# A change to a kernel

A Trainium2 kernel in raw Bass. Each change is traced through the code before it is run; then its result is given, and at the end why.

## The inputs

From the reference program:

~~~python
D_MODEL = 1024
BATCH = 1
SEQ = 256
DEPTH = 2
N_EVEN = (DEPTH + 1) // 2
N_ODD = DEPTH // 2
NORM_EPS = 1e-6
SSD_HEAD_DIM = 64
SSD_HEADS = 16
SSD_GROUPS = 2
SSD_HEADS_PER_GROUP = SSD_HEADS // SSD_GROUPS
SSD_STATE = 128
SSD_CHUNK = 128
CONV_WIDTH = 4
D_SSM = SSD_HEADS * SSD_HEAD_DIM
CONV_DIM = D_SSM + 2 * SSD_GROUPS * SSD_STATE
GLA_HEADS = 4
GLA_KEY_DIM = D_MODEL // 2
GLA_VAL_DIM = D_MODEL
GLA_HEAD_K = GLA_KEY_DIM // GLA_HEADS
GLA_HEAD_V = GLA_VAL_DIM // GLA_HEADS
GLA_GATE_RANK = 16
GLA_GATE_NORM = 16.0
GLA_CHUNK = 64
IN_SIZES = (D_SSM, CONV_DIM, SSD_HEADS, GLA_KEY_DIM, GLA_KEY_DIM, GLA_VAL_DIM, GLA_VAL_DIM, GLA_GATE_RANK)
IN_COLS = sum(IN_SIZES)
MIX_WIDTH = D_SSM + GLA_VAL_DIM
MLA_HEADS = 16
MLA_NOPE = 64
MLA_ROPE = 32
MLA_V = 64
MLA_Q_RANK = 384
MLA_KV_RANK = 256
ROPE_THETA = 10000.0
ATTN_BLOCK = 128
FFN_HIDDEN = -(-(8 * D_MODEL) // (3 * 256)) * 256
N_RET_HEADS = 4
RET_HEAD_DIM = 128
RET_WIDTH = N_RET_HEADS * RET_HEAD_DIM
def setup_inputs(seed=0):
    out = dict(first_inputs(seed))
    for name, value in second_inputs(seed + 1).items():
        if name != "x":
            out[name + "_2"] = value
    return out
def setup_inputs(seed=0):
    import zlib
    import numpy as np
    out = dict(_drawn_inputs(seed))
    spreads = {}
    factors = {'ssd_norm': 3.811,
     'gla_gk_b': 2.731,
     'gla_norm': 6.016,
     'mix_norm_odd': 8.0,
     'q_lora_norm': 8.0,
     'kv_lora_norm': 8.0,
     'q_nope_norm': 8.0,
     'q_rope_norm': 8.0,
     'k_nope_norm': 8.0,
     'k_rope_norm': 8.0,
     'ffn_norm': 2.72,
     'ret_norm_g_2': 31.237,
     'pool_scale_2': 22.693,
     'conv_b_pw1_2': 31.591,
     'conv_b_dw_2': 46.308,
     'conv_ln_g_2': 108.736,
     'conv_ln_b_2': 200.0,
     'conv_b_pw2_2': 200.0,
     'mixer_norm_g_2': 2.877,
     'ffn_norm_g_2': 8.0}
    for name, (base, spread) in spreads.items():
        noise = np.random.default_rng([zlib.crc32(name.encode()), seed]).standard_normal(out[name].shape)
        drawn = base * np.exp(spread * noise) if base else spread * noise
        out[name] = jnp.asarray(drawn.astype(out[name].dtype))
    for name, factor in factors.items():
        out[name] = (out[name] * factor).astype(out[name].dtype)
    return out
~~~

## The kernel

This version passes the check below. Parts that the changes do not touch are left out, as marked.

~~~python
from contextlib import ExitStack
import numpy as np
import concourse.bass as bass
from concourse import mybir
F32 = mybir.dt.float32
F32R = mybir.dt.float32r
I32 = mybir.dt.int32
U32 = mybir.dt.uint32
ALU = mybir.AluOpType
ACT = mybir.ActivationFunctionType
AX = mybir.AxisListType.X
P = 128
EPS = 1e-6
NR = 3
NH = 3
CH = 2048
# ... lines 17 to 26 left out
NCOL = _at
C0 = {"ident": (0, 128), "U": (128, 128), "gmask": (256, 128), "reset": (384, 256), "ones": (640, 128),
# ... lines 29 to 34 left out
def weight_plan():
    plan = [("w_in_s", 0, 8, 0, 32)]
    def stationary(w, c0, n):
        return [(w, 0, 8, c0 + 256 * j, 256) for j in range(n // 256)]
    def moving(w, c0, n):
        return [(w, 4 * k, 4, c0 + 512 * j, 512) for j in range(n // 512) for k in range(2)]
    def rows(w, n):
# ... lines 42 to 54 left out
    plan += rows("w_out", 8)[4:] + rows("w_out", 8)[:4] + ffn("0")
# ... lines 56 to 58 left out
    plan += rows("w_o", 4) + ffn("1")
    plan += moving("ret_w_in", 0, 1536) + moving("ret_w_in", 2048, 512) + moving("ret_w_in", 1536, 512) + rows("mix_w_out", 4)[2:] + rows("mix_w_out", 4)[:2] + ffn("2")
    plan += stationary("pw1", 0, 2048)
    plan += rows("pw2", 4) + ffn("3")
# ... lines 63 to 72 left out
STAGES = ("ssd", "ffn0", "mla", "ffn1", "ret", "ffn2", "conf", "ffn3", "end")
# ... lines 74 to 77 left out
PLACE = {n: i for i, n in enumerate(RING)}
ORDER = []
for _n in RING:
# ... lines 81 to 87 stand in the diff
        self.value = {}
        self.again()
    def again(self):
        self.count = {}
        self.latest = {}
    def sig(self, key, *names, by=1):
        n = self.count.get(key, 0) + by
        self.count[key] = n
        for name in names:
            self.value[name] = (self.sems[key], n)
        self.latest[key.split(".")[0]] = (self.sems[key], n)
        return self.sems[key], by
    def at(self, name):
        return self.value.get(name, (None, 0))
    def last(self, engine):
        return self.latest[engine]
class Dry:
    def skip(self, *args, **kw):
# ... lines 106 to 116 left out
    def take(self, name, bank=None, keep=False):
# ... lines 118 to 122 left out
        gone = self.tenant.get(bank)
# ... lines 124 to 130 left out
        self.arena, self.at = arena, 0
# ... lines 132 to 136 left out
def cut(ap, a, b=None):
    if b is None:
        return ap.rearrange("p (a b) -> p a b", a=a)
    return ap.rearrange("p (a b c) -> p a b c", a=a, b=b)
def bc(ap, shape, axis):
    return ap.unsqueeze(axis).to_broadcast(shape)
def f32(ap):
    return ap.bitcast(F32)
class SsdTiles:
    def __init__(self, arena):
        room = Room(arena)
        self.xbc = room(12 * 259, 12)
        self.xs = room(2048, 2)
        self.bt = room(256, 2)
        self.zs, self.gs, self.v = room(2048, 2), room(2048, 2), room(2048, 2)
        self.q, self.k, self.X, self.U = (room(1024) for _ in range(4))
        self.kend = room(1024, 2)
        self.S = room(1536, 2, 3)
        self.sT = room(1024)
        self.xdte = room(1024)
# ... lines 157 to 162 stand in the diff
        a = 12 * 259 + 2304 + 2048
        self.acc = cut(arena[:, a:a + 3072], 12)
        self.xdt = cut(arena[:, 0:2048], 2)
        (self.dtr, self.nabs, self.u, self.w1, self.lw, self.dm, self.e0, self.dt, self.a, self.ea, self.acol,
         self.eac, self.dec) = [small[:, 32 * i:32 * i + 32] for i in range(13)]
class FfnTiles:
    def __init__(self, arena):
        self.gr, self.ur = arena[:, 0:512], arena[:, 512:1024]
        self.sg = cut(arena[:, 1024:2048], 2)
        self.hh = cut(arena[:, 2048:3072], 2)
        self.dg, self.rb = arena[:, 3072:3328], arena[:, 3328:3584]
        self.rb2 = bc(self.rb, [P, 2, 256], 1)
class MlaTiles:
    def __init__(self, arena):
        room = Room(arena)
        self.c1 = room(NC1)
# ... lines 179 to 191 left out
        self.maskadd = self.c1[:, 0:256]
        self.cos, self.sin = cut(self.c1[:, 256:288], 2), cut(self.c1[:, 288:320], 2)
        self.cosq, self.sinq = room(64, 2), room(64, 2)
        self.swap = self.o[:, 0, :].rearrange("p (t h e) -> p t h e", t=2, h=16)
class RetTiles:
    def __init__(self, arena):
        room = Room(arena)
        self.c2 = room(NC2)
# ... lines 200 to 205 left out
        self.pw = room(512)
        self.yT = room(1024, 4)
        self.cs, self.sn = room(128, 2), room(128, 2)
# ... lines 209 to 213 left out
    def cst(self, name):
        a, n = C2[name]
        return self.c2[:, a:a + n]
# ... lines 217 to 225 left out
class ConfTiles:
    def __init__(self, arena):
# ... lines 228 to 238 left out
        self.rows = arena[:, LOSS_AT + CH:LOSS_AT + CH + 1024]
SSD_UNITS = [(c, g, hh) for c in range(2) for g in range(2) for hh in range(2)]
MLA_BLOCKS = [("q", 0, 16, 32, 64), ("q", 0, 8, 64, 0), ("q", 8, 8, 64, 0), ("k", 0, 8, 64, 0), ("k", 8, 8, 64, 0),
              ("v", 0, 8, 64, 0), ("v", 8, 8, 64, 0)]
MLA_ROUNDS = [x for h in range(0, 16, 4) for x in ((0, h, 4), (1, h, 2), (1, h + 2, 2))]
# ... lines 244 to 250 stand in the diff
            return ctx.enter_context(nc.sbuf_tensor(name, shape, dt))
        raw = sb("raw", [P, NR, CH])
        whi = sb("whi", [P, NH, CH], F32R)
# ... lines 254 to 257 left out
        cols = sb("cols", [P, NCOL])
        c0 = sb("c0", [P, NC0])
        st = sb("st", [P, 256])
        arena_at = nc.sbuf_base
        arena = sb("arena", [P, 24720])
        ahead = nc.alloc_sbuf_tensor_at("ahead", [P, 13312], F32R, offset=arena_at + 4 * 7808)
        early, a = {}, 0
        for n in EARLY:
            w = PLAN[n][2] * PLAN[n][4]
            early[n] = [ahead[:, a + i * w:a + i * w + w] for i in range(2)]
            a += 2 * w
# ... lines 269 to 275 stand in the diff
        ssd, ffn, mla, ret, conf = (T(arena) for T in (SsdTiles, FfnTiles, MlaTiles, RetTiles, ConfTiles))
        final_g = arena[:, 6144:7168]
        final_x = cut(arena[:, 4096:6144], 2)
        ones = c0[:, C0["ones"][0]:C0["ones"][0] + 128]
        ident = c0[:, 0:128]
        UM = c0[:, C0["U"][0]:C0["U"][0] + 128]
        gmask = c0[:, C0["gmask"][0]:C0["gmask"][0] + 128].bitcast(U32)
        reset = c0[:, C0["reset"][0]:C0["reset"][0] + 256]
        mhalf = st[:, 128:129]
        eps = c0[:, C0["eps"][0]:C0["eps"][0] + 1]
        sc = 96.0 ** -0.5
        mx, sums = st[:, 32:64], st[:, 64:96]
        def col(name, i=0, n=1, parts=P):
            if name == "gains":
                return raw[:, 0, 256 + i:257 + i]
            a = COLS[name][0] + i
            return cols[0:parts, a:a + n]
        def width(n):
            return PLAN[abs(n)][2] * PLAN[abs(n)][4]
        def bank(name):
            return banks[spots.get(name, 0)]
        def half(c):
            return slice(512 * c, 512 * c + 512)
        def xname(s, t, c):
            return f"x{s}.{t}{c}" if s else f"in.x{t}"
        def raw_part(n):
            return raw[:, LOAD[n] % NR, 0:width(n)]
# ... lines 303 to 311 left out
        def sp_load(e, name, dst, src):
            e.dma_start(dst, src).then_inc(*sig(f"sp.{name}", f"in.{name}", by=16))
        def sp_program(e):
            for t in range(2):
                sp_load(e, f"x{t}", xt[:, t, :], d_x[0, t * P:(t + 1) * P, :])
            e.dma_start(raw[:, 0, 0:384], d_ws[0, :, 0:384]).then_inc(*sig("sp.raw0", "raw0", by=16))
            sp_load(e, "half1", raw[:, 1, 0:1024], d_ws[1, :, 0:1024])
            e.dma_start(raw[:, 1, 1024:2048], d_ws[1, :, 1024:2048]).then_inc(*sig("sp.raw1", "raw1", by=16))
            e.dma_start(raw[:, 2, 0:width(2)], d_ws[2, :, 0:width(2)]).then_inc(*sig("sp.raw2", "raw2", by=16))
            sp_load(e, "cols", cols[:, :], d_cols)
# ... lines 322 to 327 stand in the diff
                if n == CHUNK["ret_w_in", 0] + 4:
                    e.wait_ge(*at("x4.11"))
                    sp_load(e, "c2", ret.c2[:, :], d_c2)
                    sp_load(e, "pw", ret.pw, d_poolw)
                    sp_load(e, "pos", ret.pi, d_pos)
                if n == CHUNK["pw2", 2]:
                    e.wait_ge(*at("tp3.m"))
                    sp_load(e, DIAG_LOADS[3], conf.diag[:, 0:DIAG_TAPS, :], d_diag[3].rearrange("p (a b) -> p a b", a=DIAG_TAPS))
                    e.wait_ge(*at(f"done{CHUNK['pw1', 4]}"))
                    sp_load(e, "rows", conf.rows, d_rows[:, 0:1024])
                for i in range(DIAG_SLOTS):
                    if n == CHUNK["gate2", 3 + i]:
                        if i == 0:
                            e.wait_ge(*at("x5.11"))
                        sp_load(e, DIAG_LOADS[i], conf.diag[:, DIAG_TAPS * i:DIAG_TAPS * i + DIAG_TAPS, :],
                                d_diag[i].rearrange("p (a b) -> p a b", a=DIAG_TAPS))
                if n == CHUNK["gate3", 6] + 4:
                    e.wait_ge(*at("x7.11"))
                    sp_load(e, "fg", final_g, d_rows[:, 1024:2048])
                old = ORDER[p - NR]
# ... lines 348 to 353 left out
                e.dma_start(raw[:, p % NR, 0:width(n)], d_ws[abs(n), :, 0:width(n)]).then_inc(
                    *sig(f"sp.raw{p % NR}", f"raw{n}", by=16))
            for t, c in ((0, 0), (0, 1), (1, 0), (1, 1)):
                e.wait_ge(*at(f"end.{t}{c}"))
                e.dma_start(d_out[0, t * P:(t + 1) * P, half(c)], final_x[:, t, half(c)]).then_inc(
                    *sig("sp.out", "out", by=16))
            e.wait_ge(*at("out"))
        def pe_program(e):
            ring = Ring(spots)
            def claim(name, b=None, keep=False):
                b, gone = ring.take(name, b, keep)
                if gone:
                    e.wait_ge(*at(gone))
                return banks[b]
# ... lines 368 to 379 left out
            def tr(out, a):
                k = a.shape[0]
                return e.transpose(out, a, ident[0:k, 0:k])
# ... lines 383 to 391 left out
            def paired(key, n, names, spot, done, mid=None):
                e.wait_ge(*at(f"hi{n}"))
                wh, wl = (cut(part, PLAN[n][2]) for part in split_parts(n))
                for i in range(2):
                    if mid and i == 1:
                        mid()
                    b = claim(names[i], spot + i)
                    fs = slice(128 * i, 128 * i + 128)
# ... lines 400 to 448 left out
            def opened(key, n, names, done, s):
                wh, wl = weights(n)
                for k0 in (0, 4):
                    for i in range(2):
# ... lines 453 to 455 left out
                        for k in range(k0, k0 + 4):
                            fs = slice(128 * i, 128 * i + 128)
# ... lines 458 to 465 left out
            def turn_slots(key, name, srcs, count, ready, spot=None):
                for j in range(0, count, 2):
                    b = claim(f"{name}.{j // 2}", spot)
# ... lines 469 to 475 left out
            def ssd_stage():
                key, T = "pe.ssd", ssd
                e.wait_ge(*at("zeros"))
                for _ in range(8):
                    e.matmul(banks[7][:, 0:256], T.M[:, 0, 0:128], T.M[:, 0, 0:256], start=True, stop=True)
                e.wait_ge(*at("in.ident"))
                bs = [claim(f"xT0.{i}") for i in range(4)]
                for t in range(2):
                    for j in range(8):
# ... lines 485 to 487 left out
                        m = tr(bs[j // 2][:, o:o + 128], T.zs[:, t, 128 * j:128 * j + 128])
                        if t and j % 2:
                            m.then_inc(*sig(key, f"xT0.{j // 2}"))
# ... lines 491 to 496 left out
                def turn_xs(t, c):
                    b = claim(f"xs{t}{c}")
                    e.wait_ge(*at("conv2"))
# ... lines 500 to 519 stand in the diff
                        claim(f"Y{c}{g}", keep=True)
                    yb = bank(f"Y{c}{g}")
                    e.wait_ge(*at(f"masked{n}"))
                    for i in range(4):
                        h = 8 * g + 4 * hh + i
                        m = e.matmul(yb[:, 64 * (4 * hh + i):64 * (4 * hh + i) + 64],
                                     T.M[:, n % 3, 128 * i:128 * i + 128], T.xdt[:, c, 64 * h:64 * h + 64],
                                     start=True, stop=True)
                    m.then_inc(*sig(key, f"y{n}"))
                    if hh == 0:
                        return
                    gsl = half(g)
                    if c == 0:
                        b = claim(f"pv{g}")
                        e.wait_ge(*at("bt"))
                        e.matmul(b[:, :], T.bt[:, g, :], T.xdte[:, gsl], start=True,
                                 stop=True).then_inc(*sig(key, f"pvm{g}"))
                    else:
                        b = claim(f"off{g}")
                        e.wait_ge(*at("pv1"))
                        e.matmul(b[:, :], T.xbc[:, 10 + g, 131:259], T.pv[:, g, :], start=True,
                                 stop=True).then_inc(*sig(key, f"off{g}"))
                    ring.kept.discard(spots[f"Y{c}{g}"])
# ... lines 543 to 549 left out
                def scores():
                    for t in range(2):
                        b = claim(f"sc{t}")
                        e.wait_ge(*at("kinv"))
                        for h in range(4):
                            sl = slice(256 * h + 128 * t, 256 * h + 128 * t + 128)
                            m = e.matmul(b[:, 128 * h:128 * h + 128], T.k[:, sl], T.q[:, sl], start=True, stop=True)
                        m.then_inc(*sig(key, f"sc{t}"))
                def states(h):
                    vs = slice(256 * h, 256 * h + 256)
# ... lines 560 to 563 left out
                    for c in (0, 2, 1):
                        rows = slice(64 * (c % 2), 64 * (c % 2) + 64)
                        m = e.matmul(bb[c % 2][:, 256 * (c // 2):256 * (c // 2) + 256],
                                     T.kend[rows, c // 2, 128 * h:128 * h + 128], T.v[rows, c // 2, vs], start=True,
                                     stop=True)
                    m.then_inc(*sig(key, f"st{h}"))
                def head(h, spot=None):
                    vs = slice(256 * h, 256 * h + 256)
                    s_ = T.S[:, h % 2]
                    b = claim(f"o{h}", spot)
# ... lines 574 to 584 left out
                for j in range(6):
                    stationary(key, 1 + j, claim(f"cv{j}"), f"cv{j}")
                    if j == 0:
                        b = claim("glT")
                        e.wait_ge(*at("gl"))
                        for t in range(2):
                            m = tr(b[:, 32 * t:32 * t + 32], T.glT[0:32, 128 * t:128 * t + 128])
                        m.then_inc(*sig(key, "glT"))
                    if j == 2:
                        gb = [claim("gk0"), claim("gk1")]
                        e.wait_ge(*at("in.w2"))
                        for h in range(4):
                            m = e.matmul(gb[h // 2][:, 256 * (h % 2):256 * (h % 2) + 256],
                                         T.w2[0:16, 128 * h:128 * h + 128], T.glT[0:16, :], start=True, stop=True)
                        m.then_inc(*sig(key, "gk"))
                    if j == 4:
# ... lines 601 to 607 stand in the diff
                        turn_xs(0, 0)
                        turn_xs(0, 1)
                    if i == 3:
# ... lines 611 to 613 left out
                        for g in range(2):
                            m = tr(b[:, 128 * g:128 * g + 128], T.xbc[:, 8 + g, 3:131])
                        m.then_inc(*sig(key, "btT"))
# ... lines 617 to 625 stand in the diff
                    turn_slots(key, f"ot{j}", lambda t, i: src[:, t, 128 * (kt + i):128 * (kt + i) + 128], 2,
                               f"yg{j}" if j < 4 else ("ys" if j == 4 else None), j if j < 2 else None)
                for c in range(4):
                    bs = [claim(f"gz{c}.{t}") for t in range(2)]
                    moving(key, 15 + 2 * c, bs, 512, 0)
# ... lines 631 to 637 stand in the diff
                        states(0)
                    elif c == 2:
                        states(2)
                        head(1)
                    else:
                        head(3, 5)
                        turn(0)
                    moving(key, 16 + 2 * c, bs, 512, 4, f"gzm{c}")
# ... lines 646 to 657 stand in the diff
                turn(1)
                bs = open_out(0)
                ring.over = (0, 1, 2, 3)
# ... lines 661 to 688 left out
            def mla_stage():
# ... lines 690 to 699 left out
                def project(bi):
                    kind, h0, nh, d, o0 = MLA_BLOCKS[bi]
                    kk, base = (3, 0) if kind == "q" else (2, 3)
                    n = CHUNK["w_uq", bi] if kind == "q" else CHUNK["w_ukv", (bi - 3) // 2]
                    wh, wl = weights(n)
                    cc = 512 if bi in (4, 6) else 0
                    for t in range(2):
                        b = claim(f"pj{bi}.{t}")
                        for k in range(kk):
                            if bi in (0, 3) and t == 0:
                                e.wait_ge(*at(f"kvlo{k}" if kind == "k" else f"cqlo{k}"))
# ... lines 711 to 713 left out
                        fin = t == 1 and (kind == "q" or bi in (4, 6))
# ... lines 715 to 740 left out
                def mix(i):
# ... lines 742 to 747 left out
                    for h in range(nh):
                        if h % (nh // 2) == 0:
                            e.wait_ge(*at(f"cp{i}.{h // (nh // 2)}" if i % 2 else f"cp{i}"))
                        hh = 4 * t + (h0 + h) % 4
                        for kt in range(t + 1):
                            pp = 128 * (h * (t + 1) + kt)
                            m = e.matmul(ob[:, 64 * hh:64 * hh + 64], T.PT[i % 2][:, pp:pp + 128],
# ... lines 755 to 796 left out
            def ret_stage():
# ... lines 798 to 852 left out
                def pooled():
                    e.wait_ge(*at("in.pw"))
                    for i in range(4):
# ... lines 856 to 860 left out
                        if i % 2:
                            m.then_inc(*sig(key, f"pw.{i // 2}"))
# ... lines 863 to 992 left out
        def act_program(e):
            def hi(n):
                if n >= len(PLAN):
                    return
                e.wait_ge(*at(f"raw{n}"))
# ... lines 998 to 1004 left out
            def squares(key, s, t, c, spot):
                e.wait_ge(*at(xname(s, t, c)))
                i = 2 * t + c
                run(key, f"sq{s}.{t}{c}", banks[spot][:, :], xt[:, t, half(c)], ACT.Square, scale=1.0 / 32.0,
# ... lines 1009 to 1033 left out
            def ssd_stage():
                key, T = "act.ssd", ssd
                e.dma_start(ident, d_c0[:, 0:128]).then_inc(*sig("act.ident", "in.ident", by=16))
                for t in range(2):
                    squares(key, 0, t, 0, 2 * t)
                for t in range(2):
                    e.wait_ge(*at(f"r0.{t}"))
                    run(key, f"xn{t}0", T.zs[:, t, 0:384], xt[:, t, 0:384], ACT.Copy, scale=st[:, 4 + t:5 + t])
# ... lines 1042 to 1044 left out
                e.activation(whi[:, 1, 1024:2048], raw[:, 1, 1024:2048], ACT.Copy).then_inc(*sig("act.hi", "hi1.b"))
                e.wait_ge(*at("in.cols"))
                hi(2)
                def exps(n):
                    e.wait_ge(*at(f"d{n}"))
                    run(key, f"e{n}", T.M[:, n % 3, :], T.M[:, n % 3, :], ACT.Exp)
# ... lines 1051 to 1062 left out
                for j in range(6):
# ... lines 1064 to 1068 left out
                    run(key, None, T.xbc[:, 2 * j:2 * j + 2, 3:259], cut(b[:, :], 2), ACT.Copy)
# ... lines 1070 to 1078 left out
                    if j == 2:
                        e.wait_ge(*at("w1"))
                        run(key, "lw", T.lw, T.w1, ACT.Ln)
                        e.wait_ge(*at("gk"))
                        for h in range(4):
                            run(key, f"X{h}", T.X[:, 256 * h:256 * h + 256],
                                bank(f"gk{h // 2}")[:, 256 * (h % 2):256 * (h % 2) + 256], ACT.Identity,
                                bias=col("gk_b", h))
                        tally.value["gk0.gone"], tally.value["gk1.gone"] = at("X1"), at("X3")
                    if j == 4:
                        e.wait_ge(*at("U0"))
                        run(key, "U1", T.U, T.U, ACT.Exp)
# ... lines 1091 to 1096 stand in the diff
                    hi(9 + i)
                    e.wait_ge(*at(f"kq{i}"))
                    run(key, f"kq{i}.gone", dst[:, half(i % 2)], bank(f"kq{i}")[:, :], ACT.Copy)
                    if i < 2:
                        e.wait_ge(*at("conv"))
                        for j in ((0,), (1, 2))[i]:
                            run(key, f"conv{j}", T.xbc[:, 4 * j:4 * j + 4, 3:259], T.acc[:, 4 * j:4 * j + 4, :],
# ... lines 1104 to 1136 left out
                for c in range(4):
# ... lines 1138 to 1152 left out
                    for t in range(2):
                        dst = T.gs if c < 2 else T.zs
# ... lines 1155 to 1164 left out
                for c in range(2):
                    for g in range(2):
                        i = 8 + 2 * c + g
                        e.wait_ge(*at(f"zy{c}{g}"))
                        run(key, "zsq", T.xs[:, c, half(g)], T.zs[:, c, half(g)], ACT.Square, accum_out=st[:, i:i + 1])
# ... lines 1170 to 1461 left out
        def dve_program(e):
            def own():
                e.wait_ge(*last("dve"))
            def lo(n, a=0, b=None):
# ... lines 1466 to 1470 left out
                e.tensor_tensor(l[:, a:b], raw_part(n)[:, a:b], f32(h[:, a:b]), ALU.subtract).then_inc(
# ... lines 1472 to 1474 left out
            def ts(key, names, out, a, s1, op0, s2=None, op1=None):
                if op1 is None:
                    e.tensor_scalar(out, a, s1, None, op0).then_inc(*sig(key, *names))
                else:
                    e.tensor_scalar(out, a, s1, s2, op0, op1).then_inc(*sig(key, *names))
            def stt(key, names, out, a, s, b, op0, op1):
                e.scalar_tensor_tensor(out=out, in0=a, scalar=s, in1=b, op0=op0, op1=op1).then_inc(*sig(key, *names))
            def copy(key, names, out, a):
                e.tensor_copy(out, a).then_inc(*sig(key, *names))
# ... lines 1484 to 1489 left out
            def fill_x(key, s, gname, g0, part=range(8)):
                for k in part:
                    i, j = k // 2, k % 2
                    e.wait_ge(*at(f"xhi{s}.{2 * i + 1}"))
                    stt(key, [f"xlo{s}.{k}"] + ([f"xT{s}.{i}.gone"] if j else []), alo[:, k, :],
                        bank(f"xT{s}.{i}")[:, 256 * j:256 * j + 256], col(gname, g0 + k), f32(ahi[:, k, :]), ALU.mult,
                        ALU.subtract)
            def fill(key, turned, slots, his, los, gains):
                for j, slot in enumerate(slots):
# ... lines 1499 to 1501 left out
                    if gains[j] is None:
                        tt(key, names, alo[:, slot, :], src, f32(ahi[:, slot, :]), ALU.subtract)
                    else:
                        stt(key, names, alo[:, slot, :], src, gains[j], f32(ahi[:, slot, :]), ALU.mult, ALU.subtract)
# ... lines 1506 to 1525 left out
            def ssd_stage():
                key, T = "dve.ssd", ssd
                e.memset(T.M[:, 0, 0:256], 0.0).then_inc(*sig(key, "zeros"))
                for t in range(2):
                    e.wait_ge(*at(f"in.x{t}"))
                    i = 2 * t + 1
                    e.scalar_tensor_tensor(out=T.M[:, 1 + t, 0:512], in0=xt[:, t, 512:1024], scalar=1.0 / 1024.0,
# ... lines 1533 to 1536 left out
                for t in range(2):
                    e.wait_ge(*at(f"r0.{t}"))
                    ts(key, [f"xn{t}1"], T.zs[:, t, 384:1024], xt[:, t, 384:1024], st[:, 4 + t:5 + t], ALU.mult)
                fill_x(key, 0, "gains", 0)
                e.wait_ge(*at("hi1.b"))
                for a, x in ((1024, "lo1.b"), (1536, "lo1.d")):
                    tt(key, [x], wlo[:, 1, a:a + 512], raw[:, 1, a:a + 512], f32(whi[:, 1, a:a + 512]), ALU.subtract)
                e.wait_ge(*at("in.cols"))
                lo(2)
                e.wait_ge(*at("in.c0"))
                e.wait_ge(*at("small"))
                copy(key, ["gl", "small.gone"], T.glT[0:32, :], bank("small")[0:32, 0:256])
                def conv(j):
                    for w in range(3):
                        for ft in (2 * j, 2 * j + 1):
                            e.wait_ge(*at(f"cvd{ft}" if w else f"acc{ft}"))
                            stt(key, ["conv", f"cvd{ft}"], T.acc[:, ft, :], T.xbc[:, ft, w:w + 256],
# ... lines 1554 to 1567 stand in the diff
                    if hh == 0:
                        e.wait_ge(*at(f"cb{c}{g}"))
                        own()
                        tt(key, [f"cb{c}{g}.gone"], T.cb4, bank(f"cb{c}{g}")[:, 0:128], UM, ALU.mult)
                    e.wait_ge(*at(f"e{n}"))
                    own()
                    if c == 0:
                        w = slice(512 * g + 256 * hh, 512 * g + 256 * hh + 256)
                        tt(key, [], cut(T.xdte[:, w], 4), cut(T.xdt[:, 0, w], 4),
                           cut(m, 4)[:, :, 127:128].to_broadcast([P, 4, 64]), ALU.mult)
# ... lines 1578 to 1593 left out
                def states(h):
# ... lines 1595 to 1599 left out
                    copy(key, [], s_[:, 0, :], bank(f"stA{h}")[:, 0:256])
                    own()
                    stt(key, [f"stB{h}.gone"], s_[:, 1, :], s_[:, 0, :], T.dec[:, 4 * h + 1:4 * h + 2],
                        bank(f"stB{h}")[:, 0:256], ALU.mult, ALU.add)
                    own()
                    stt(key, [f"S{h}", f"stA{h}.gone"], s_[:, 2, :], s_[:, 1, :], T.dec[:, 4 * h + 2:4 * h + 3],
                        bank(f"stA{h}")[:, 256:512], ALU.mult, ALU.add)
                def head(h):
                    vs = slice(256 * h, 256 * h + 256)
                    e.wait_ge(*at(f"rh{h}"))
                    e.wait_ge(*at("gz1.1.gone"))
                    for t in range(2):
                        i = 12 + 2 * h + t
                        stt(key, [f"yg{h}", f"o{h}.gone"], T.gs[:, t, vs], bank(f"o{h}")[:, 256 * t:256 * t + 256],
                            st[:, i:i + 1], T.gs[:, t, vs], ALU.mult, ALU.mult)
                for j in range(6):
                    lo(3 + j)
                    conv(j)
                    if j == 0:
                        e.wait_ge(*at("glT"))
                        for t in range(2):
                            tt(key, ["glT.gone"], T.dtr[:, 16 * t:16 * t + 16], bank("glT")[:, 32 * t + 16:32 * t + 32],
# ... lines 1622 to 1624 left out
                    if j == 1:
                        e.wait_ge(*at("u"))
                        ts(key, ["w1"], T.w1, T.u, 1.0, ALU.add)
                        own()
                        ts(key, [], T.dm, T.w1, 1.0, ALU.subtract)
                        own()
                        ts(key, [], T.e0, T.dm, 0.0, ALU.is_equal)
# ... lines 1632 to 1648 left out
                            ALU.mult)
                    if j == 3:
                        e.wait_ge(*at("X3"))
# ... lines 1652 to 1658 stand in the diff
                        ts(key, ["U2"], T.U, T.U, 1.0, ALU.add)
                    if j == 5:
                        e.wait_ge(*at("U3"))
                        own()
                        tt(key, [], T.U, T.X, T.U, ALU.subtract)
                for i in range(4):
                    lo(9 + i)
                    if i == 0:
                        own()
                        for h in range(4):
                            hs = slice(256 * h, 256 * h + 256)
# ... lines 1670 to 1680 left out
                decays(0)
                lo(14)
                masked(0)
                decays(1)
                e.wait_ge(*at("g1"))
                copy(key, [], T.dec[:, 0:16], cut(T.U, 16)[:, :, 63])
# ... lines 1687 to 1689 left out
                tt(key, ["Uend"], cut(T.U, 16), cut(T.X, 16)[:, :, 63:64].to_broadcast([P, 16, 64]), cut(T.X, 16),
                   ALU.subtract)
                lo(15)
                masked(1)
                decays(2)
# ... lines 1695 to 1697 left out
                decays(3)
# ... lines 1699 to 1705 left out
                decays(4)
# ... lines 1707 to 1709 left out
                decays(5)
# ... lines 1711 to 1718 left out
                decays(6)
# ... lines 1720 to 1723 left out
                decays(7)
# ... lines 1725 to 1745 left out
                for c in range(2):
                    for g in range(2):
                        tt(key, [f"zy{c}{g}"], T.zs[:, c, half(g)], T.zs[:, c, half(g)], T.xs[:, c, half(g)], ALU.mult)
                e.wait_ge(*at("rz"))
                for c in range(2):
                    for g in range(2):
                        i = 8 + 2 * c + g
                        ts(key, ["ys"], T.zs[:, c, half(g)], T.zs[:, c, half(g)], st[:, i:i + 1], ALU.mult)
# ... lines 1754 to 1757 left out
            def ffn_stage(f):
# ... lines 1759 to 1802 left out
                if f > 1:
                    n = CHUNK[f"down{f}", 10] + 2
                    residual(key, s, 0, (0,))
                    if f == 3:
                        e.wait_ge(*at("in.fg"))
# ... lines 1808 to 1817 left out
            def mla_stage():
# ... lines 1819 to 1823 left out
                e.wait_ge(*at("in.c1"))
# ... lines 1825 to 1843 left out
                def finish(i):
                    bi, t = i // 2, i % 2
                    kind, h0, nh, d, o0 = MLA_BLOCKS[bi]
# ... lines 1847 to 1923 left out
            def ret_stage():
# ... lines 1925 to 1946 left out
                def rotate(src, rot, t, name):
                    s4, r4 = cut(src[:, t, :], 4), cut(rot[:, t, :], 4)
                    x1, x2 = s4[:, :, 0:64], s4[:, :, 64:128]
                    cb, sb_ = bc(T.cs[:, t, :], [P, 4, 64], 1), bc(T.sn[:, t, :], [P, 4, 64], 1)
# ... lines 1951 to 1971 left out
                def outputs():
                    e.wait_ge(*at("bim0"))
                    own()
                    copy(key, ["bi0.gone"], ro[:, 0, :], bank("bi0")[:, :])
                    moments(0)
                    e.wait_ge(*at("crossm"))
                    tt(key, ["cross.gone"], cut(ro[:, 1, :], 4), cut(bank("cross")[:, :], 4),
                       bc(T.cst("qdec"), [P, 4, 128], 2), ALU.mult)
                    e.wait_ge(*at("bim1"))
                    own()
                    tt(key, ["bi1.gone"], ro[:, 1, :], ro[:, 1, :], bank("bi1")[:, :], ALU.add)
                    moments(1)
                    for j in range(2):
                        fill(key, f"pw.{j}", [8 + 2 * j, 9 + 2 * j], [f"phi{2 * j}", f"phi{2 * j + 1}"],
                             [f"plo{2 * j}", f"plo{2 * j + 1}"], [col("pool_scale", 2 * j), col("pool_scale", 2 * j + 1)])
                for i in range(5):
                    n = CHUNK["ret_w_in", 2 * i]
                    lo(n + 2)
                    if i == 0:
                        e.wait_ge(*at("in.pos"))
                        e.wait_ge(*at("in.c2"))
# ... lines 1993 to 2037 left out
            def conf_stage():
# ... lines 2039 to 2145 left out
                e.wait_ge(*at("in.rows"))
# ... lines 2147 to 2164 left out
        def pool_program(e):
            e.memset(mhalf, -0.5).then_inc(*sig("pool.ssd"))
# ... lines 2167 to 2190 left out
            def ssd_stage():
# ... lines 2192 to 2195 left out
                e.tensor_copy(whi[:, 0, 0:256], raw[:, 0, 0:256]).then_inc(*sig(key))
                own()
                tt(key, ["lo0"], wlo[:, 0, 0:256], raw[:, 0, 0:256], f32(whi[:, 0, 0:256]), ALU.subtract)
                e.wait_ge(*at("in.half1"))
                e.tensor_copy(whi[:, 1, 0:1024], raw[:, 1, 0:1024]).then_inc(*sig(key))
# ... lines 2201 to 2203 left out
                e.memset(T.xbc[:, :, 0:3], 0.0).then_inc(*sig(key, "zpad"))
# ... lines 2205 to 2302 left out
def shape_constants():
    i = np.arange(P)
    c0 = np.zeros((P, NC0), np.float32)
# ... lines 2306 to 2308 left out
    c0[:, 384:640] = (np.arange(256) % 64 != 0)[None, :]
    c0[:, 640:768] = 1.0
    c0[:, 768] = EPS
    c1 = np.zeros((P, NC1), np.float32)
    c1[:, 128:256] = np.where(i[None, :] <= i[:, None], 0.0, -1e30)
    inv = (1.0 / (np.float32(10000.0) ** (np.arange(0, 32, 2, dtype=np.float32) / np.float32(32)))).astype(np.float32)
    ang = (np.arange(256, dtype=np.float32)[:, None] * inv[None, :]).astype(np.float32).astype(np.float64)
    c1[:, 256:288] = np.cos(ang).reshape(2, P, 16).transpose(1, 0, 2).reshape(P, 32)
    c1[:, 288:320] = np.sin(ang).reshape(2, P, 16).transpose(1, 0, 2).reshape(P, 32)
    c2 = np.zeros((P, NC2), np.float32)
    lg = np.log1p(-(2.0 ** (-5.0 - np.arange(4))))
    rel = i[None, :] - i[:, None]
    for h in range(4):
        c2[:, 128 * h:128 * h + 128] = np.where(rel >= 0, np.exp(lg[h] * np.maximum(rel, 0)), 0.0) * 128.0 ** -0.5
        c2[:, 512 + h] = np.exp(lg[h] * (127.0 - i)) * 128.0 ** -0.5
        c2[:, 516 + h] = np.exp(lg[h] * (i + 1.0))
    f = np.arange(64, dtype=np.float32)
    c2[:, 520:584] = (np.float32(10000.0) ** (-f / np.float32(64)))[None, :]
    t = np.arange(256)
    for gi, w in enumerate((2, 4, 8, 16)):
        s = t[:, None]
        band = ((s <= t[None, :]) & (s > t[None, :] - w)) / np.minimum(t + 1, w)[None, :] - (s == t[None, :])
        c2[:, 584 + 384 * gi:584 + 384 * gi + 256] = band[0:128]
        c2[:, 584 + 384 * gi + 256:584 + 384 * gi + 384] = band[128:256, 128:256]
    return c0, c1, c2
def pack_inputs(a):
# ... lines 2335 to 2350 left out
    for n, (name, k0, kn, c0, cn) in enumerate(PLAN):
        part = w[name][128 * k0:128 * (k0 + kn), c0:c0 + cn].reshape(kn, P, cn)
        ws[n, :, 0:kn * cn] = part.transpose(1, 0, 2).reshape(P, kn * cn)
    cols = np.zeros((P, NCOL), np.float32)
    def put(name, v, off=0):
        o = COLS[name][0] + off
        v = np.asarray(v).reshape(-1, P).T
        cols[:, o:o + v.shape[1]] = v
# ... lines 2359 to 2377 left out
    for name, key in (("qfull", "q_nope_norm"), ("kfull", "k_nope_norm")):
        cols[:, COLS[name][0]] = 1.0
        cols[0:64, COLS[name][0]] = a[key][0]
    for name in ("dt_bias", "a_log", "d_skip", "q_rope_norm", "k_rope_norm"):
        o, n = COLS[name]
        cols[:, o:o + n] = a[name][0][None, :]
    rows = np.zeros((P, 2048), np.float32)
    rows[:, 0:1024] = a["conv_b_pw2_2"][0][None, :]
    rows[:, 1024:2048] = a["final_norm_g_2"][None, :]
    diag = np.zeros((len(DIAG_LOADS), P, DIAG_TAPS, P), np.float32)
# ... lines 2388 to 2392 left out
    diag = diag.reshape(len(DIAG_LOADS), P, DIAG_TAPS * P)
    c0, c1, c2 = shape_constants()
    ws[0, :, 256:264] = np.asarray(a["mix_norm_even"]).reshape(-1, P).T[:, 0:8]
    return {
        "d_x": np.ascontiguousarray(a["x"]), "d_ws": ws, "d_cols": cols, "d_c0": c0, "d_c1": c1, "d_c2": c2,
        "d_gkw2": np.ascontiguousarray(a["gla_gk_w2"][0]),
        "d_poolw": np.ascontiguousarray(a["pool_w_2"][0].transpose(1, 0, 2).reshape(P, 512)),
        "d_rows": rows,
        "d_pos": np.ascontiguousarray(a["positions_2"].reshape(2, P).T),
        "d_diag": diag,
    }
def kernel(**inputs):
    import concourse.bacc as _bacc
    from concourse.bass_utils import run_bass_kernel_spmd as _run
    nc = _bacc.Bacc("TRN2", target_bir_lowering=False, num_devices=1)
    arrays = pack_inputs({n: np.asarray(v) for n, v in inputs.items()})
# ... lines 2409 to 2414 stand in the diff
~~~

## The check

Each version is built for the chip and then run in the instruction-level simulator with its race detector on. The run must end, and the outputs must be finite and agree with the reference within bounds. A version can fail by a data race, a semaphore race, a deadlock, NaN or inf, wrong values, a read of memory that it has not written, or a refusal by the build. The simulator fills memory that was never written with NaN and refuses most reads of bytes that still belong to an earlier tile.

## Change 1, to the kernel above

~~~diff
--- before.py
+++ after.py
@@ -81,7 +81,7 @@
     ORDER += [_n] + [m for m, behind in EARLY.items() if behind == _n] + [-m for m, behind in LOSS.items() if behind == _n]
 LOAD = {n: i for i, n in enumerate(ORDER)}
 DIAG_LOADS = tuple(f"diag{i}" for i in range(4))
-LOADS = DIAG_LOADS + ("x0", "x1", "half1", "c0", "cols", "w2", "c1", "c2", "pw", "pos", "rows", "fg")
+LOADS = DIAG_LOADS + ("acum0", "acum1", "x0", "x1", "half1", "c0", "cols", "w2", "c1", "c2", "pw", "pos", "rows", "fg")
 class Tally:
     def __init__(self, sems):
         self.sems = sems
@@ -157,6 +157,7 @@
         self.M = room(1536, 3)
         self.pv = room(1024, 2)
         self.cb4 = room(128)
+        self.rows = (cut(self.gs.rearrange("p a b -> p (a b)"), 16), cut(self.zs.rearrange("p a b -> p (a b)"), 16))
         self.glT = room(256)
         small = room(32 * 14)
         self.w2 = room(512)
@@ -244,7 +245,7 @@
 HEADS_AT = {0: 3, 3: 4, 4: 5, 6: 6, 7: 7}
 KV_SLOTS = (8, 9, 10, 11, 0)
 OUT_SLOTS = ((1, 2), (3, 4), (8, 9), (10, 11))
-def build(nc, d_x, d_ws, d_cols, d_c0, d_c1, d_c2, d_gkw2, d_poolw, d_rows, d_pos, d_diag, d_out):
+def build(nc, d_acum, d_x, d_ws, d_cols, d_c0, d_c1, d_c2, d_gkw2, d_poolw, d_rows, d_pos, d_diag, d_out):
     ctx = ExitStack()
     with ctx:
         def sb(name, shape, dt=F32):
@@ -269,7 +270,7 @@
         losses = nc.alloc_sbuf_tensor_at("losses", [P, CH * len(LOSS)], F32R, offset=arena_at + 4 * LOSS_AT)
         banks = [ctx.enter_context(nc.psum_tensor(f"pb{i}", [P, 512], F32)) for i in range(8)]
         keys = [f"{e}.{s}" for e in ("pe", "act", "dve", "pool") for s in STAGES]
-        keys += ["act.hi", "dve.lo"] + [f"sp.raw{i}" for i in range(NR)] + [f"sp.{n}" for n in LOADS] + ["sp.out", "act.ident"]
+        keys += ["act.hi", "dve.lo"] + [f"sp.raw{i}" for i in range(NR)] + [f"sp.{n}" for n in LOADS] + ["sp.out", "act.ident", "act.acum"]
         tally = Tally({k: ctx.enter_context(nc.semaphore("s_" + k.replace(".", "_"))) for k in keys})
         sig, at, last = tally.sig, tally.at, tally.last
         spots = {}
@@ -322,6 +323,12 @@
             sp_load(e, "c0", c0[:, 128:NC0], d_c0[:, 128:NC0])
             sp_load(e, "w2", ssd.w2[0:16, :], d_gkw2)
             for p, n in enumerate(ORDER[3:], 3):
+                if n == 12:
+                    e.wait_ge(*at("acum.out"))
+                    e.wait_ge(*at("xT0.3"))
+                    for c in range(2):
+                        sp_load(e, f"acum{c}", ssd.rows[c].rearrange("p a b -> p (a b)"),
+                                d_acum[16 * c:16 * c + 16, :].rearrange("(o a) b -> o (a b)", o=1).to_broadcast([P, 2048]))
                 if n == CHUNK["w_ukv", 1]:
                     e.wait_ge(*at("x2.11"))
                     sp_load(e, "c1", mla.c1[:, :], d_c1)
@@ -500,20 +507,11 @@
                     for i in range(4):
                         m = tr(b[:, 128 * i:128 * i + 128], T.xbc[:, 4 * c + i, 3 + 128 * t:131 + 128 * t])
                     m.then_inc(*sig(key, f"xsT{t}{c}"))
-                def decays(n, spot=None):
-                    c, g, hh = SSD_UNITS[n]
-                    if hh == 0:
-                        b = claim(f"cb{c}{g}")
-                        cs = slice(3 + 128 * c, 131 + 128 * c)
-                        e.matmul(b[:, 0:128], T.xbc[:, 8 + g, cs], T.xbc[:, 10 + g, cs], start=True,
-                                 stop=True).then_inc(*sig(key, f"cb{c}{g}"))
-                    b = claim(f"dec{n}", spot)
-                    e.wait_ge(*at("a"))
-                    for i in range(4):
-                        h = 16 * c + 8 * g + 4 * hh + i
-                        m = e.matmul(b[:, 128 * i:128 * i + 128], T.a[:, h:h + 1].to_broadcast([P, P]), UM,
-                                     start=True, stop=True)
-                    m.then_inc(*sig(key, f"dec{n}"))
+                def pairing(c, g):
+                    b = claim(f"cb{c}{g}")
+                    cs = slice(3 + 128 * c, 131 + 128 * c)
+                    e.matmul(b[:, 0:128], T.xbc[:, 8 + g, cs], T.xbc[:, 10 + g, cs], start=True,
+                             stop=True).then_inc(*sig(key, f"cb{c}{g}"))
                 def outputs(n):
                     c, g, hh = SSD_UNITS[n]
                     if hh == 0:
@@ -601,7 +599,8 @@
                         b = claim("acol")
                         e.wait_ge(*at("a"))
                         e.wait_ge(*at("in.c0"))
-                        e.matmul(b[:, 0:32], UM, T.a, start=True, stop=True).then_inc(*sig(key, "acolm"))
+                        e.matmul(b[:, 0:32], UM, T.a, start=True, stop=True)
+                        e.matmul(b[0:32, 128:256], T.a, UM, start=True, stop=True).then_inc(*sig(key, "acolm"))
                 for i in range(4):
                     stationary(key, 7 + i, claim(f"kq{i}"), f"kq{i}")
                     if i == 2:
@@ -617,9 +616,10 @@
                 for c in range(2):
                     bs = [claim(f"v{c}.{t}") for t in range(2)]
                     moving(key, 11 + 2 * c, bs, 512, 0)
-                    decays(0) if c == 0 else (outputs(0), decays(2))
+                    pairing(0, 0) if c == 0 else (outputs(0), pairing(0, 1))
                     moving(key, 12 + 2 * c, bs, 512, 4, f"vm{c}")
-                    decays(1) if c == 0 else (outputs(1), decays(3))
+                    if c == 1:
+                        outputs(1)
                 def turn(j):
                     kt = 2 * j if j < 4 else 2 * (j - 4)
                     src = T.gs if j < 4 else T.zs
@@ -631,7 +631,7 @@
                     if c < 3:
                         outputs(2 * c + 2)
                     if c < 2:
-                        decays(2 * c + 4)
+                        pairing(1, c)
                     if c == 0:
                         kend_turn()
                     elif c == 1:
@@ -646,12 +646,10 @@
                     if c < 3:
                         outputs(2 * c + 3)
                     if c == 0:
-                        decays(5)
                         scores()
                     elif c == 1:
                         states(1)
                         head(0, 4)
-                        decays(7, 5)
                     elif c == 2:
                         states(3)
                         head(2, 4)
@@ -1091,6 +1089,8 @@
                     if j == 5:
                         e.wait_ge(*at("acol"))
                         run(key, "eac", T.eac, T.acol, ACT.Exp)
+                        e.wait_ge(*at("acum"))
+                        e.dma_start(d_acum, T.glT[0:32, 0:128]).then_inc(*sig("act.acum", "acum.out", by=16))
                         e.wait_ge(*at("U2"))
                         run(key, "U3", T.U, T.U, ACT.Ln)
                 for i, dst in enumerate((T.k, T.k, T.q, T.q)):
@@ -1554,14 +1554,14 @@
                                 col("conv_w", 12 * w + ft), T.acc[:, ft, :], ALU.mult, ALU.add)
                 def decays(n):
                     c, g, hh = SSD_UNITS[n]
-                    e.wait_ge(*at(f"dec{n}"))
+                    e.wait_ge(*at(f"in.acum{c}"))
                     if n >= 3:
                         e.wait_ge(*at(f"y{n - 3}"))
                     own()
                     for i in range(4):
                         h = 16 * c + 8 * g + 4 * hh + i
-                        ts(key, [f"d{n}", f"dec{n}.gone"], T.M[:, n % 3, 128 * i:128 * i + 128],
-                           bank(f"dec{n}")[:, 128 * i:128 * i + 128], T.acol[:, h:h + 1], ALU.subtract, 0.0, ALU.min)
+                        ts(key, [f"d{n}"], T.M[:, n % 3, 128 * i:128 * i + 128], T.rows[c][:, h - 16 * c, :],
+                           T.acol[:, h:h + 1], ALU.subtract, 0.0, ALU.min)
                 def masked(n):
                     c, g, hh = SSD_UNITS[n]
                     m = T.M[:, n % 3, :]
@@ -1652,7 +1652,9 @@
                         stt(key, ["U0"], T.U, T.X, -1.0, T.X, ALU.mult, ALU.min)
                     if j == 4:
                         e.wait_ge(*at("acolm"))
-                        copy(key, ["acol", "acol.gone"], T.acol, bank("acol")[:, 0:32])
+                        copy(key, ["acol"], T.acol, bank("acol")[:, 0:32])
+                        e.wait_ge(*at("gk"))
+                        copy(key, ["acum", "acol.gone"], T.glT[0:32, 0:128], bank("acol")[0:32, 128:256])
                         own()
                         ts(key, [], T.X, T.X, 0.0, ALU.min)
                         e.wait_ge(*at("U1"))
@@ -2409,6 +2411,7 @@
     args = [nc.dram_tensor(n, v.shape, mybir.dt.from_np(v.dtype), kind="ExternalInput").ap()
             for n, v in arrays.items()]
     out = nc.dram_tensor("out", (1, 256, 1024), F32, kind="ExternalOutput").ap()
-    build(nc, *args, out)
+    acum = nc.dram_tensor("acum", (32, 128), F32, kind="Internal").ap()
+    build(nc, acum, *args, out)
     r = _run(nc, [arrays], core_ids=[0])
     return r.results[0]["out"]
~~~

### Trace

1. The diff, hunk by hunk.
- `LOADS` gains `acum0`, `acum1`, so there are semaphores `sp.acum0` and `sp.acum1`.
- `SsdTiles` gains `rows`, two views: `T.gs` and `T.zs`, each reshaped to 16 x 128.
- `build` gains `d_acum`, and `keys` gains `act.acum`.
- `sp_program`, at `n == 12`: two waits, then two broadcast loads into `ssd.rows[0]` and `ssd.rows[1]`.
- PE: `decays` becomes `pairing`, which keeps only the `cb{c}{g}` matmul. The `dec{n}` claims and matmuls go.
- PE at j == 4: a second matmul into the `acol` bank, partitions 0:32, columns 128:256.
- PE call sites: `pairing(0,0)`, `(0,1)`, `(1,0)`, `(1,1)`; three bare `decays` go.
- ACT at j == 5: a wait on `acum` and a DMA from `T.glT[0:32, 0:128]` to `d_acum`.
- DVE `decays`: waits on `in.acum{c}`, reads `T.rows[c]` in place of the PSUM bank.
- DVE at j == 4: a second copy, PSUM to `T.glT`; `acol.gone` moves to it.
- The host makes an Internal DRAM tensor of (32, 128).

2. Is the new matmul legal, and does it hold the right numbers? `e.matmul(b[0:32, 128:256], T.a, UM, ...)` has stationary [128, 32] and moving [128, 128], so the output is [32, 128], fp32, at start partition 0. Row h holds the sum over s of a[s,h]·U[s,t], the same running sum that the removed broadcast matmul put on every partition. Both matmuls carry `start=True` in one bank. As the Trainium skill's PSUM page states, that flag clears status bits and not data, and neither group accumulates later, so columns 0:32 survive. The signal `acolm` sits on the second matmul; matmuls complete in program order per the TensorE page, so it covers both.

3. Does the DVE copy into `T.glT[0:32, 0:128]` hit a live reader? Earlier readers are the `glT` transposes at j == 0 and the gk matmuls reading `T.glT[0:16, :]` at j == 2. The copy follows `e.wait_ge(*at("gk"))`, and `gk` is signalled by the last gk matmul, later on the PE than the transposes. Nothing printed reads the old contents afterwards. Closed by that wait.

4. Is the DRAM round trip ordered? ACT waits on `acum`, then issues its DMA with `acum.out` by 16. SP does `e.wait_ge(*at("acum.out"))` before both loads. Row block `16 * c : 16 * c + 16` flattens to 2048 elements and is broadcast over 128 partitions; `T.rows[c][:, h - 16 * c, :]` for c = 0, h = 0 reads elements 0:128, and for c = 1, h = 31 reads row 15. Indices agree. `in.acum{c}` is what DVE waits for, and `sp_load` defines that name.

5. Can SP stall the ring? At n == 12 it needs `acum.out`, which needs ACT at j == 5 and PE `acolm` at j == 4, i.e. weight chunks up to 6 or so. Chunks through 11 are issued already. No cycle shows here.

6. Who else owns the bytes of `rows[1]`, that is `T.zs`? The normalised x lives there and is read by the transposes signalling `xT0.{j // 2}`. The last, t = 1 and j = 7, signals `xT0.3`, and SP waits on it. For the earlier life of zs this closes. The later life is the gate write `dst = T.gs if c < 2 else T.zs` on ACT, which has to follow `decays(7)`; the ACT lines between are left out, so whether an `exps(7)` stands before it is not visible.

7. Who else owns the bytes of `rows[0]`, that is `T.gs`? Offsets in the arena:
- `xbc` 12 x 259 = 3108, so 0 to 3108.
- `xs` 2048, to 5156.
- `bt` 256, to 5412.
- `zs` 2048, to 7460.
- `gs` 2048, 7460 to 9508.
- `v` 2048, 9508 to 11556.
The line `a = 12 * 259 + 2304 + 2048` gives 3108 + 2304 + 2048 = 7460, and `self.acc = cut(arena[:, a:a + 3072], 12)` covers 7460 to 10532. So `acc` lies exactly over `gs` and the first half of `v`. Tiles ft = 0..7 of `acc` are the 2048 columns of `gs`, which are the target of the `acum0` load.

8. Is `acc` dead when SP writes? Its printed users:
- DVE `conv(j)` for j = 0..5 writes ft 2j and 2j + 1. Those with ft < 8 are j = 0..3, before the j == 4 copy that signals `acum`, in DVE program order.
- ACT reads it in the `for i, dst in enumerate((T.k, T.k, T.q, T.q))` loop: `run(key, f"conv{j}", T.xbc[:, 4 * j:4 * j + 4, 3:259], T.acc[:, 4 * j:4 * j + 4, :], ...`. At i = 0, j = 0 reads ft 0..3, columns 7460 to 8484. At i = 1, j = 1 reads ft 4..7, columns 8484 to 9508; j = 2 reads the part in `v`.
Both of the first two lie inside `gs`. On ACT they come after the j loop, so after the issue of the `acum` DMA at j == 5, after `hi(9 + i)`, `kq{i}` and `conv`.

9. Does anything make the SP load wait for `conv0` and `conv1`? The explicit waits are `acum.out` and `xT0.3`. `acum.out` fires when a DMA issued before those activations lands, so it says nothing of them. What about SP's ring waits? Before n == 12, the previous entry had waited for its `old = ORDER[p - NR]`; with neighbours 8, 9, 10, 11 that is chunk 8, whose `lo(8)` runs at j = 5 on DVE. The split of chunk 9 is ACT's `hi(9)` at i = 0, ahead of `conv0`. To cover `conv1`, a chunk split after i = 1 on ACT, 11 or later, would have to be consumed first. That requires three extra entries in `ORDER` between 11 and 12. `EARLY` and `LOSS` are left out, but `ahead` starts at arena column 7808, inside the `acc` range, so such entries have no room this early. The exact ring wait is left out too.

10. How long is the window? On the ACT queue, after the DMA issue, come the `U2` wait, `Ln`, the split of chunk 9, the wait for `kq0`, a copy, the wait on `conv` (set by DVE at j = 5), then `conv0`; `conv1` follows another split and `kq1`. Meanwhile SP needs one small DMA to land, then issues a 1 MiB load. Whichever comes first, nothing orders them. If the load wins, the convolution output for those channels is taken from cumulative sums, and x and values go wrong as well.

11. Remaining place: the gate write into `gs` at c = 0 against `decays(3)`, which reads `rows[0]`. The removed code read PSUM here, so this dependency is new; ACT lines 1104 to 1152 decide it and are left out. `decays` itself reads SBUF at fp32 with a [P,1] scalar, which is legal on VectorE.

12. Weighing. The certain fault is step 8 and 9: the DMA write of `acum0` into columns 7460 to 9508 and ACT's reads of `T.acc` over the same columns have no ordering edge. The race detector should report it before any output is compared; wrong values would be the runner-up. The possible gate-write conflict of steps 6 and 11 is the same kind. Forecast: a data race.

Verdict before the run: it fails with a data race (chance of passing: 6 in 100).

### Result

The version failed with a data race.

~~~text
RaceCondition: Single-core race (core 0)
READ(arena) without proper synchronization with prior op WRITE(arena) that updates s_sp_acum0 to 16, but this READ only waited on s_sp_acum0 >= 0. The prior op is SDMA packets on HWDGE queue of SP (qSPDynamicHW) engines 0,1,2,3,4,5,6,7,8,9,10,11,12,13,14,15 (#18 on engine 0).
Prior Instruction I-87 :  SP DMACopy wait:S[s_pe_ssd]>=4 out=[dt.float32@arena_set+7460:[[24720, 128], [1, 2048]]] in=[dt.float32@acum_set:[[0, 128], [1, 2048]]] queue=qSPDynamicHW mode=Copy oob_is_err=True cce_op=AluOpType.bypass single_packet=False ant_dge_precooked=True  update:S[s_sp_acum0]+=16
Current Instruction I-11117 : ACT Activation wait:S[s_dve_ssd]>=72 out=[dt.float32@arena_set+3:[[24720, 128], [259, 4], [1, 256]]] in=[dt.float32@arena_set+7460:[[24720, 128], [1, 1024]], 0, 1, 0] func=ActivationFunctionType.Silu  update:S[s_act_ssd]++1
~~~

## Trying a fix

Steps 8 and 9 found this: I-87 is the `acum0` load into arena columns from 7460, and I-11117 is `conv0`, the Silu read of `T.acc` there. SP must wait for `conv1`, whose count on the same ACT semaphore includes `conv0`; moving `rows` would need room elsewhere.

~~~diff
--- before.py
+++ after.py
@@ -326,4 +326,5 @@
                 if n == 12:
                     e.wait_ge(*at("acum.out"))
+                    e.wait_ge(*at("conv1"))
                     e.wait_ge(*at("xT0.3"))
                     for c in range(2):
~~~

`conv1` covers both reads under `gs`. It needs chunks only through 10, already issued when SP reaches 12, so no cycle appears. Gate writes are likely ordered: if they go by `half(c % 2)` after `gzm{c}`, the PE has by then run `outputs(2 * c + 2)`, past the `decays` that read those columns. The new bank order and left-out users of `zs` or `gs` remain risks, but a pass is more likely than not. Chance of passing: 75 in 100.

The patched version passed the check.

The run confirms that `conv1` is reachable and orders the load; the patch cures the fault. It gives more order than `acum1` needs: `zs`, columns 5412 to 7460, misses `acc`, yet that load waits for `conv1` too, as do chunk 12 and SP's later loads. The forecast rested on left-out lines for `ORDER`, the gate writes and bank order; no fault showed there. The fix's `outputs(2 * c + 2)` does not exist at c = 3; there `outputs(7)`, run at c = 2, takes its place. The patched version was not run on a chip.

## Why change 1 failed

A semaphore raised by a DMA proves that DMA's own transfer and what is ordered before it, and nothing of what ACT reads later on its queue; a load that overwrites such a read needs a wait that covers it. SP had none for `conv0`, which ACT's printed lines place behind the DMA that raises `acum.out`; the message names that load and that read.

The kernel before the change has the same overlay. There the first printed line that picks `gs` as a destination after `acc` is in ACT's gate loop (the write itself is left out), and the PE's `turn_xs`, which waits for `conv2`, comes before the matmuls whose results that loop takes.

A chip could compute wrong values: the Trainium skill's overview page calls unsynced access to the same memory a real hazard. Not run.

The trace in hindsight. The forecast of a data race was right, and steps 7 to 9 decided it. `conv1` overlaps in the same way, but no run shows it alone.

Step 1's "three bare `decays`" is right only as a count of lines: four PE calls, `decays(1)`, `decays(3)`, `decays(5)` and `decays(7, 5)`, go without a `pairing` in their place.

Step 5 is false in a detail: "weight chunks up to 6 or so". DVE runs `lo(3 + j)` before the copy at j = 4, so `acum` needs chunk 7; its conclusion stands, as the patched version ended.

Step 10's "x and values go wrong as well" is false if it means GLA's `v`: the load ends at column 9508, where `v` begins, so it reaches only tiles 0 to 7 of `acc`.

Step 9's remark that early entries "have no room" is a guess, since `EARLY` and `LOSS` are left out; the result settles that no ring wait covered `conv0`.

Steps 6 and 11, the gate writes into `zs` and `gs`, rested on left-out lines. If those writes go by `half(c % 2)`, step 11 names the wrong pair: at c = 0 they cover the columns that `decays(0)` and `decays(2)` read, not those of `decays(3)`. The patched version keeps those accesses, and its check reported nothing there.

To carry over. When a change gives an existing buffer a new writer, compute its columns and list every overlay of them, then check that the write is ordered after the last earlier access to each and before the next use; a semaphore raised by an operation that is not itself ordered after that earlier access does not show it.
